# A change to a kernel

A Trainium2 kernel in Tile for eight cores. Each change is traced through the code before it is run; then its result is given, and at the end why.

## The inputs

From the reference program:

~~~python
D_MODEL = 1024
BATCH = 1
SEQ = 256
DEPTH = 1
RET_HEADS = 4
RET_DV = D_MODEL // RET_HEADS
RET_DK = RET_DV // 2
RET_CHUNK = 128
SC_WIDTH = D_MODEL
CONV_WIDTH = 3
NSA_DH = 64
NSA_HEADS = D_MODEL // NSA_DH
NSA_KV_HEADS = 4
NSA_HPG = NSA_HEADS // NSA_KV_HEADS
CMP_BLOCK = 32
CMP_STRIDE = 16
CMP_HIDDEN = 256
SLC_BLOCK = 64
N_SELECT = 16
WINDOW = 512
Q_CHUNK = 64
D_FF = ((8 * D_MODEL // 3 + 127) // 128) * 128
N_BRANCH = 3
EPS = 1e-6
NEG = -1e30
FORCE = 1e6
RET_QK_W = RET_HEADS * RET_DK
RET_V_W = RET_HEADS * RET_DV
NSA_Q_W = NSA_HEADS * NSA_DH
NSA_KV_W = NSA_KV_HEADS * NSA_DH
IN_SPLITS = (RET_QK_W, RET_QK_W, RET_V_W, RET_V_W, SC_WIDTH, SC_WIDTH, SC_WIDTH,
             NSA_Q_W, 6 * NSA_KV_W, 3 * NSA_HEADS, N_BRANCH * D_MODEL)
IN_WIDTH = sum(IN_SPLITS)
IN_OFFSETS = tuple(np.cumsum(IN_SPLITS)[:-1].tolist())
kernel_name = 'hybrid_retention_shortconv_nsa_block'
_drawn_inputs = setup_float32
def setup_float32(seed: int = 0) -> dict:
    key = jax.random.key(0)
    ks = jax.random.split(key, 17)
    nrm = jax.random.normal
    f32 = jnp.float32
    return {
        'x': nrm(ks[0], (BATCH, SEQ, D_MODEL), f32),
        'attn_norm_w': 1.0 + 0.02 * nrm(ks[1], (DEPTH, D_MODEL), f32),
        'w_in': nrm(ks[2], (DEPTH, D_MODEL, IN_WIDTH), f32) * D_MODEL ** -0.5,
        'ret_norm_w': 1.0 + 0.02 * nrm(ks[3], (DEPTH, RET_V_W), f32),
        'w_ret_out': nrm(ks[4], (DEPTH, RET_V_W, D_MODEL), f32) * RET_V_W ** -0.5,
        'sc_conv_w': nrm(ks[5], (DEPTH, CONV_WIDTH, SC_WIDTH), f32) * CONV_WIDTH ** -0.5,
        'w_sc_out': nrm(ks[6], (DEPTH, SC_WIDTH, D_MODEL), f32) * SC_WIDTH ** -0.5,
        'nsa_cmp_pos': 0.02 * nrm(ks[7], (DEPTH, 2, CMP_BLOCK, NSA_DH), f32),
        'nsa_cmp_w1': nrm(ks[8], (DEPTH, 2, CMP_BLOCK * NSA_DH, CMP_HIDDEN), f32) * (CMP_BLOCK * NSA_DH) ** -0.5,
        'nsa_cmp_w2': nrm(ks[9], (DEPTH, 2, CMP_HIDDEN, NSA_DH), f32) * CMP_HIDDEN ** -0.5,
        'w_nsa_out': nrm(ks[10], (DEPTH, NSA_Q_W, D_MODEL), f32) * NSA_Q_W ** -0.5,
        'w_mix_out': nrm(ks[11], (DEPTH, D_MODEL, D_MODEL), f32) * D_MODEL ** -0.5,
        'ffn_norm_w': 1.0 + 0.02 * nrm(ks[12], (DEPTH, D_MODEL), f32),
        'w_ffn_up': nrm(ks[13], (DEPTH, D_MODEL, 2 * D_FF), f32) * D_MODEL ** -0.5,
        'ffn_conv_w': nrm(ks[14], (DEPTH, CONV_WIDTH, 2 * D_FF), f32) * CONV_WIDTH ** -0.5,
        'w_ffn_down': nrm(ks[15], (DEPTH, D_FF, D_MODEL), f32) * D_FF ** -0.5,
        'final_norm_w': 1.0 + 0.02 * nrm(ks[16], (D_MODEL,), f32),
    }
def setup_float32(seed=0):
    import zlib
    import numpy as np
    out = dict(_drawn_inputs(seed))
    spreads = {}
    factors = {'ret_norm_w': 8.0, 'nsa_cmp_pos': 39.574, 'ffn_norm_w': 4.457, 'final_norm_w': 8.161}
    for name, (base, spread) in spreads.items():
        noise = np.random.default_rng([zlib.crc32(name.encode()), seed]).standard_normal(out[name].shape)
        drawn = base * np.exp(spread * noise) if base else spread * noise
        out[name] = __import__('jax').numpy.asarray(drawn.astype(out[name].dtype))
    for name, factor in factors.items():
        out[name] = (out[name] * factor).astype(out[name].dtype)
    return out
def setup_inputs():
    return {k: jnp.asarray(v).astype(jnp.bfloat16) for k, v in setup_float32(0).items()}
~~~

## The kernel

This version passes the check below. Lines that stand in the diff are not repeated here, as marked.

~~~python
import ml_dtypes
# ... lines 2 to 7 stand in the diff
AF = mybir.ActivationFunctionType
AX = mybir.AxisListType
ET = mybir.EngineType
C8 = ("core_a", "core_b", "hbm")
NEG = -1e30
EPS = 1e-6
def input_shard_spec():
    return {
        "w_ret_out": (None, None, C8),
        "w_sc_out": (None, None, C8),
        "w_nsa_out": (None, None, C8),
        "w_mix_out": (None, None, C8),
        "w_ffn_down": (None, None, C8),
        "sc_conv_w": (None, None, C8),
        "ret_norm_w": (None, C8),
        "ffn_norm_w": (None, C8),
        "final_norm_w": (C8,),
    }
def _tables():
    p = np.arange(128)
    t = np.arange(256, dtype=np.float64)
    theta = 10000.0 ** (-np.linspace(0.0, 1.0, 64))
    ang = theta[:, None] * t[None, :]
    cos = np.concatenate([np.cos(ang)] * 2, 0)
    sin = np.concatenate([np.sin(ang)] * 2, 0)
    perm = np.zeros((128, 128))
    for m in range(64):
        perm[m + 64, m] = -1.0
        perm[m, m + 64] = 1.0
    n = np.arange(16)
    cmask = np.zeros((128, 2, 16))
    any1 = np.zeros((128, 2))
    for tt in range(2):
        tok = tt * 128 + p
        cmask[:, tt, :] = np.where(16 * n[None, :] + 31 <= tok[:, None], 0.0, NEG)
        any1[:, tt] = tok >= 31
    cols = [cos, sin, perm, cmask.reshape(128, 32), any1]
    tab = np.concatenate(cols, 1)
    off, o = [], 0
    for c in cols:
        off.append(o)
        o += c.shape[1]
    lg = np.log1p(-(2.0 ** (-5.0 - np.arange(4, dtype=np.float64))))
    dt = np.zeros((4, 128, 384))
    q = np.arange(256)
    for h in range(4):
        rel0 = q[None, :] - p[:, None]
        d0 = np.where(rel0 >= 0, np.exp(lg[h] * np.maximum(rel0, 0)), 0.0)
        dt[h, :, 0:256] = d0
        dt[h, :, 256:384] = d0[:, 0:128]
    dt *= 128.0 ** -0.5
    return tab.astype(ml_dtypes.bfloat16), off, dt.astype(ml_dtypes.bfloat16)
MS = [(0, 128), (128, 128), (256, 96)]
WINDOW = 3.6
MANUAL = {ET.PE, ET.SP, ET.Pool, ET.DVE, ET.Activation}
def kernel(tc, ins, outs):
    nc = tc.nc
    tab_np, off, dt_np = _tables()
    tab_d = nc.inline_tensor(tab_np, name="tab")
    dt_d = nc.inline_tensor(dt_np, name="dtab")
    with (
        tc.sbuf_pool(name="sb", bufs=1) as sb,
        tc.psum_pool(name="pz", bufs=3) as pz_pool,
        tc.psum_pool(name="pq", bufs=5) as pq_pool,
    ):
        with tc.manual_schedule(engines=MANUAL):
            _body(tc, nc, ins, outs, tab_np.shape[1], off, tab_d, dt_d, sb, pz_pool, pq_pool)
def _body(tc, nc, ins, outs, tabw, off, tab_d, dt_d, sb, pz_pool, pq_pool):
    V, A, G, T, S = nc.vector, nc.scalar, nc.gpsimd, nc.tensor, nc.sync
    def st(shape, dt, name):
        return sb.tile(shape, dt, name=name)
    def psz(shape, dt=F):
        return pz_pool.tile(shape, dt, name="pz", tag="pz")
    def psq(shape, dt=F):
        return pq_pool.tile(shape, dt, name="pq", tag="pq")
    yall = [st([128, 8, 256], BF, f"yall{b}") for b in range(3)]
    mall = st([128, 8, 256], BF, "mall")
# ... lines 85 to 92 stand in the diff
    A.dma_start(out=xt[:, 1, :], in_=x[128:256, :])
    stA = st([8, 128], BF, "stA")
    A.dma_start(out=stA[:], in_=ins["attn_norm_w"][0].rearrange("(k p) -> k p", p=128))
# ... lines 96 to 104 stand in the diff
    def load(out, in_, cost, after=None):
        i = S.dma_start(out=out, in_=in_)
        tot = 0.0
        for nm, c in reversed(hist):
            tot += c
            if tot > WINDOW:
                tc.add_manual_dep(i.ins, nm, SYNC)
                break
# ... lines 113 to 140 stand in the diff
        load(w1[:, hf * 8:hf * 8 + 8, :], w1v[:, hf * 8:hf * 8 + 8, :], 1.55)
    w2 = st([128, 2, 64], BF, "w2")
# ... lines 143 to 156 stand in the diff
    oload("w_ret_out")
    oload("w_sc_out")
    oload("w_nsa_out")
    xo = st([128, 2, 128], BF, "xo")
    load(xo[:], x.rearrange("(t p) c -> p t c", p=128)[:, :, bass.ds(r * 128, 128)], 0.3)
    fnr = st([1, 128], BF, "fnr")
    load(fnr[:], ins["final_norm_w"][:].rearrange("(q f) -> q f", q=1), 0.1)
    oload("w_mix_out")
    wup = st([128, 8, 2, 352], BF, "wup")
    wupd = ins["w_ffn_up"][0].rearrange("(p k) n -> p k n", k=8)
    wdn = st([128, 3, 8, 128], BF, "wdn")
    wdnd = ins["w_ffn_down"][0].rearrange("(R c) n -> c R n", R=8)
    cosT = tab[:, off[0]:off[0] + 256]
    sinT = tab[:, off[1]:off[1] + 256]
    perm = tab[:, off[2]:off[2] + 128]
    cmask = tab[:, off[3]:off[3] + 32].rearrange("p (t n) -> p t n", t=2)
    any1 = tab[:, off[4]:off[4] + 2]
    mhalf = st([128, 2], F, "mhalf")
    ones = st([128, 128], BF, "ones")
    warm = st([128, 256], BF, "warm")
    V.memset(warm[:], 0.0)
    V.memset(ones[:], 1.0)
# ... lines 179 to 186 stand in the diff
    V.memset(cm4[:], 0.0)
    cm2 = st([128, 2, 256], BF, "cm2")
    V.memset(cm2[:], 0.0)
    uu = st([128, 3, 2, 258], BF, "uu")
    V.memset(uu[:, :, :, 0:2], 0.0)
    u = st([128, 258], BF, "scu")
    V.memset(u[:, 0:2], 0.0)
# ... lines 194 to 215 stand in the diff
                        compare_op=OP.is_ge, fill=NEG)
        ssq = st([128, 2, 2], F, "ssq")
        junk = st([128, 2, 1024], BF, "junk")
# ... lines 219 to 228 stand in the diff
                                   op0=OP.mult, op1=OP.mult, accum_out=ssq[:, t, 1:2])
# ... lines 230 to 242 stand in the diff
                    T.matmul(pt[:, k, t * 128:(t + 1) * 128], lhsT=xt[:, t, kk * 128:(kk + 1) * 128], rhs=dgx[:, t, :],
                             start=True, stop=True)
            for k in range(2):
                kk = k2 * 2 + k
                if k2 % 2 == 0:
# ... lines 248 to 297 stand in the diff
            PT[t] = st([128, 4 * (t + 1), 128], BF, f"PT{t}")
            nmx[t] = st([128, 4], F, f"nmx{t}")
            sums[t] = st([128, 4], F, f"sums{t}")
            cc_[t] = st([128, 2, 2], F, f"cc{t}")
# ... lines 302 to 313 stand in the diff
            V.tensor_tensor(out=cc_[t][:], in0=sums[t][:].rearrange("p (i b) -> p i b", i=2), in1=gat[:, t, :, 1:3], op=OP.mult)
# ... lines 315 to 381 stand in the diff
        V.tensor_copy(out=hx[:], in_=ph[:, :, 0:15])
        V.tensor_tensor(out=hu[:], in0=hx[:], in1=hx[:], op=OP.mult)
# ... lines 384 to 448 stand in the diff
                            in1=cmask[:, t:t + 1, 0:15].to_broadcast([128, 2, 15]), op=OP.add)
        nmc = st([128, 2, 2, 1], F, "nmc")
        smc = st([128, 2, 2, 1], F, "smc")
# ... lines 452 to 478 stand in the diff
                o = oT[i * 64:(i + 1) * 64, t * 128:(t + 1) * 128]
                first = True
                for b in range(2):
                    for kt in range(t + 1):
                        T.matmul(o, lhsT=vsw[:, kt, b * 64:(b + 1) * 64], rhs=PT[t][:, (i * 2 + b) * (t + 1) + kt, :],
                                 start=first, stop=False)
                        first = False
# ... lines 486 to 492 stand in the diff
        for m, (c0, n) in enumerate(MS):
# ... lines 494 to 523 stand in the diff
        warm_into(pm, 8)
        for t in range(2):
            T.matmul(pm[:, t * 128:(t + 1) * 128], lhsT=xo[:, t, :], rhs=ident2[:], start=(t == 0), stop=False)
        pfn = psq([128, 128])
        T.matmul(pfn[:], lhsT=ones[0:1, :], rhs=fnr[:], start=True, stop=True)
        fnw = st([128, 128], F, "fnw")
        A.copy(fnw[:], pfn[:])
        wm()
        for k in range(8):
            T.matmul(pm[:], lhsT=wout["w_mix_out"][:, k, :], rhs=mall[:, k, :], start=False, stop=(k == 7))
        xw = st([128, 256], BF, "xw")
        V.tensor_scalar(out=xw[:], in0=pm[:], scalar1=vech[:, 4:5], scalar2=None, op0=OP.mult)
        wx = send(xall, xw[:], 4)
        sq = st([128, 256], BF, "sq")
        A.activation(sq[:], pm[:], AF.Square, scale=0.5)
        xmine = st([128, 256], BF, "xmine")
        V.tensor_scalar(out=xmine[:], in0=pm[:], scalar1=0.5, scalar2=None, op0=OP.mult)
        pss = psq([128, 2])
        for t in range(2):
            T.matmul(pss[:, t:t + 1], lhsT=sq[:, t * 128:(t + 1) * 128], rhs=ones[:, 0:1], start=True, stop=True)
        ssm = st([128, 2], F, "ssm")
        V.tensor_copy(out=ssm[:], in_=pss[:])
        ws = send(ssall, ssm[:], 5, "R p f -> S p R f")
        for m, (c0, n) in enumerate(MS):
            load(wdn[0:n, m], wdnd[c0:c0 + n], 2.0, after=cc.last_trigger)
        wx()
        rbc = st([128, 256], F, "rbc")
        gt = st([128, 3, 256], BF, "gt")
        th = {}
        def up(m, av):
# ... lines 554 to 560 stand in the diff
        def ev(m, av, p):
            c = MS[m][1]
            V.tensor_tensor(out=uu[0:c, m, av, 2:258], in0=p[0:c, :], in1=rbc[0:c, :], op=OP.mult)
        def conv(m, av):
            c = MS[m][1]
            p = psq([128, 256])
            for tap in range(3):
                T.matmul(p[0:c, :], lhsT=dg[0:c, m, av, tap, 0:c], rhs=uu[0:c, m, av, tap:tap + 256], start=(tap == 0), stop=(tap == 2))
            return p
        def glu_a(m):
            c = MS[m][1]
            p = conv(m, 0)
            h = st([128, 256], F, f"fth{m}")
            A.activation(h[0:c, :], p[0:c, :], AF.Tanh, scale=0.5)
            V.scalar_tensor_tensor(out=h[0:c, :], in0=h[0:c, :], scalar=1.0, in1=p[0:c, :], op0=OP.add, op1=OP.mult)
            th[m] = h
        wg = [None] * 3
        def glu_v(m):
            c = MS[m][1]
            p = conv(m, 1)
            V.scalar_tensor_tensor(out=gt[0:c, m, :], in0=th[m][0:c, :], scalar=0.5, in1=p[0:c, :], op0=OP.mult, op1=OP.mult)
            wg[m] = send(gall[m], gt[0:c, m, :], 6 + m, "R p f -> S p R f")
        p00 = up(0, 0)
        ws()
        r2 = st([128, 2], F, "r2")
        V.tensor_reduce(out=r2[:], in_=ssall[:].rearrange("p r t -> p t r"), axis=AX.X, op=OP.add)
        rsqrt(r2[:], r2[:], 1.0 / 1024)
        dr = st([128, 2, 128], BF, "dr")
        for t in range(2):
            V.tensor_scalar(out=dr[:, t, :], in0=ident[:], scalar1=r2[:, t:t + 1], scalar2=None, op0=OP.mult)
        p01 = up(0, 1)
        pbc = psq([128, 256])
        for t in range(2):
            T.matmul(pbc[:, t * 128:(t + 1) * 128], lhsT=ones[:], rhs=dr[:, t, :], start=True, stop=True)
        A.copy(rbc[:], pbc[:])
        ev(0, 0, p00)
        ev(0, 1, p01)
        p10 = up(1, 0)
        ev(1, 0, p10)
        glu_a(0)
        p11 = up(1, 1)
        ev(1, 1, p11)
        glu_v(0)
        p20 = up(2, 0)
        ev(2, 0, p20)
        glu_a(1)
        p21 = up(2, 1)
        ev(2, 1, p21)
# ... lines 609 to 636 stand in the diff
~~~

## The check

Each version is built for the chip and then run in the instruction-level simulator with its race detector on. The run must end, and the outputs must be finite and agree with the reference within bounds. A version can fail by a data race, a semaphore race, a deadlock, NaN or inf, wrong values, a read of memory that it has not written, or a refusal by the build. The simulator fills memory that was never written with NaN and refuses most reads of bytes that still belong to an earlier tile. Tile gives a tile its slot at its first write; tiles of one tag take their slots in the order in which the code first writes them, while other ready work may be reordered; a deadlock over slots is found when the kernel is built. The race detector takes semaphore waits and drains, with what follows from them, as order. Queue order serves between TensorE's matmuls and transposes, except in the row-tile case below; on another engine it does not order a compute instruction's write after an earlier compute instruction's read, whatever the distance. It also counts as data races, when nothing orders them, two engines on one PSUM bank and 32-partition quadrant, reads included; two matmuls from different row tiles of one tiling mode into one bank and quadrant; and two Pool instructions in which different Q7 cores both read or both write the same 16 partitions, the cores being counted from each operand's start partition. A wait on an engine's compute instruction covers its earlier compute instructions. Most reads of SBUF or PSUM bytes last written under another tensor's name are refused, padding included.

## Change 1, to the kernel above

~~~diff
--- before.py
+++ after.py
@@ -2,6 +2,7 @@
 import numpy as np
 import concourse.bass as bass
 from concourse import mybir
+from concourse.replica_groups import get_cc_xor_peer_info
 BF = mybir.dt.bfloat16
 F = mybir.dt.float32
 OP = mybir.AluOpType
@@ -85,8 +86,16 @@
     xall = st([128, 8, 256], BF, "xall")
     ssall = st([128, 8, 2], F, "ssall")
     gall = [st([n, 8, 256], BF, f"gall{m}") for m, (_, n) in enumerate(MS)]
-    fall = st([128, 8, 130], F, "fall")
-    call = st([64, 8, 80], BF, "call")
+    fall = st([128, 8, 128], F, "fall")
+    fssall = st([128, 8, 2], F, "fssall")
+    kvx = st([128, 2, 256], BF, "kvx")
+    rqx = st([128, 2, 256], BF, "rqx")
+    bsx = st([128, 2, 12], F, "bsx")
+    scr = st([128, 256], BF, "scr")
+    sbx = st([128, 2, 256], BF, "sbx")
+    sgx = st([128, 2, 256], BF, "sgx")
+    cxx = st([64, 2, 80], BF, "cxx")
+    shared = yall + [mall, xall, ssall] + gall + [fall, fssall, kvx, rqx, bsx, scr, sbx, sgx, cxx]
     x = ins["x"][0]
     xt = st([128, 2, 1024], BF, "xt")
     S.dma_start(out=xt[:, 0, :], in_=x[0:128, :])
@@ -96,9 +105,10 @@
     r = S.partition_id()
     g = r // 2
     half = r % 2
-    vpid = V.partition_id()
-    vhalf = vpid % 2
-    vslot = (vpid // 2) * 2
+    vhalf = V.partition_id() % 2
+    ahalf = A.partition_id() % 2
+    def slot(t, h):
+        return t[:, bass.ds(h, 1), :].rearrange("p a b -> p (a b)")
     win = ins["w_in"][0].rearrange("(k p) n -> p k n", p=128)
     hist = []
     SYNC = mybir.DependencyInfo(mybir.DependencyClass.Sync, mybir.DependencyReason.DATA)
@@ -113,28 +123,27 @@
         if after is not None:
             tc.add_manual_dep(i.ins, after.ins.name, SYNC)
         hist.append((i.ins.name, cost))
-    def wload(name, offs, width):
-        w = st([128, 8, width * len(offs)], BF, name)
-        for i, o in enumerate(offs):
-            load(w[:, :, i * width:(i + 1) * width], win[:, :, bass.ds(o, width)], min(width, 128) / 128 * 1.46)
+    def wload(name, pieces):
+        w = st([128, 8, sum(n for _, n in pieces)], BF, name)
+        c = 0
+        for o, n in pieces:
+            load(w[:, :, c:c + n], win[:, :, bass.ds(o, n)], {6: 0.4, 64: 0.73, 128: 1.46, 256: 1.56}[n])
+            c += n
         return w
-    wkk = wload("wkk", [7168 + c * 256 + g * 64 for c in (2, 4)], 64)
-    wq = wload("wq", [6144 + r * 128], 128)
-    wkc = wload("wkc", [7168 + half * 256 + g * 64], 64)
+    wkv = wload("wkv", [(7168 + (2 + j) * 256 + half * 512 + g * 64, 64) for j in range(2)])
+    wq = wload("wq", [(6144 + r * 128, 128)])
+    wkc = wload("wkc", [(7168 + half * 256 + g * 64, 64), (8704 + r * 6, 6)])
     posr = st([32, 64], BF, "posr")
     load(posr[:], ins["nsa_cmp_pos"][0][bass.ds(half, 1)].rearrange("c l d -> l (c d)"), 0.1)
-    wkv = st([128, 8, 134], BF, "wkv")
-    for i, c in enumerate((3, 5)):
-        load(wkv[:, :, i * 64:i * 64 + 64], win[:, :, bass.ds(7168 + c * 256 + g * 64, 64)], 0.73)
-    load(wkv[:, :, 128:134], win[:, :, bass.ds(8704 + r * 6, 6)], 0.4)
-    tab = st([128, tabw], BF, "tab_s")
-    load(tab[:], tab_d[:], 0.6)
-    wrqk = wload("wrqk", [g * 128, 512 + g * 128], 128)
     stC = st([5, 128], BF, "stC")
     load(stC[0:1, :], ins["ret_norm_w"][:, :], 0.1)
     load(stC[1:4, :], ins["sc_conv_w"][0], 0.1)
     load(stC[4:5, :], ins["ffn_norm_w"][:, :], 0.1)
-    wrv = wload("wrv", [1024 + g * 256], 256)
+    wr = wload("wr", [(half * 512 + g * 128, 128)])
+    tab = st([128, tabw], BF, "tab_s")
+    load(tab[:], tab_d[:], 0.6)
+    wrv = wload("wrv", [(1024 + r * 128, 128)])
+    wsc = wload("wsc", [(4096 + half * 1024 + g * 256, 256)])
     w1 = st([128, 16, 256], BF, "w1")
     w1v = ins["nsa_cmp_w1"][0][bass.ds(half, 1)].rearrange("c (j p) h -> p (c j) h", p=128)
     for hf in range(2):
@@ -143,14 +152,14 @@
     load(w2[:], ins["nsa_cmp_w2"][0][bass.ds(half, 1)].rearrange("c (h p) d -> p (c h) d", p=128), 0.2)
     dT = st([128, 384], BF, "dT")
     load(dT[:], dt_d[:][bass.ds(g, 1)].rearrange("a p n -> p (a n)"), 0.3)
-    wrg = wload("wrg", [2048 + r * 128], 128)
-    wsc = wload("wsc", [3072 + i * 1024 + r * 128 for i in (1, 2, 0)], 128)
+    wsb = wload("wsb", [(3072 + g * 256 - half * 1024, 256)])
     wout = {}
     def oload(nme):
         w = st([128, 8, 128], BF, nme + "_s")
         load(w[:], ins[nme][0].rearrange("(p k) n -> p k n", k=8), 0.78)
         wout[nme] = w
-    wmg = wload("wmg", [8752 + i * 1024 + r * 128 for i in (0, 1, 2)], 128)
+    wmg = wload("wmg", [(8752 + half * 1024 + g * 256, 256)])
+    wmg2 = wload("wmg2", [(8752 + 2048 + r * 128, 128)])
     stB = st([6, 352], BF, "stB")
     for av in range(2):
         load(stB[av * 3:av * 3 + 3, :], ins["ffn_conv_w"][0][:, bass.ds(av * 2816 + r * 352, 352)], 0.1)
@@ -179,8 +188,7 @@
     V.memset(mhalf[:], -0.5)
     PcT = st([128, 2, 2, 128], BF, "PcT")
     V.memset(PcT[:], 0.0)
-    cx = st([64, 80], BF, "cx")
-    V.memset(cx[:], 0.0)
+    V.memset(cxx[:], 0.0)
     vc = st([128, 64], BF, "vc")
     V.memset(vc[:], 0.0)
     cm4 = st([128, 4, 128], BF, "cm4")
@@ -194,22 +202,29 @@
     ident = st([128, 128], BF, "ident")
     G.affine_select(out=ident[:], in_=ones[:], pattern=[[-1, 128]], base=0, channel_multiplier=1,
                     compare_op=OP.is_equal, fill=0.0)
-    def warmup(n):
-        p = psq([128, 256])
-        for _ in range(n):
-            T.matmul(p[:], lhsT=warm[:, 0:128], rhs=warm[:], start=True, stop=True)
     def rsqrt(dst, src, scale, eps=EPS):
         V.tensor_scalar(out=dst, in0=src, scalar1=scale, scalar2=eps, op0=OP.mult, op1=OP.add)
         G.tensor_tensor(out=dst, in0=dst, in1=mhalf[:, 0:dst.shape[1]], op=OP.pow)
     PAT = "R (x k) f -> S (R x) k f"
-    with tc.collective(replica_groups=[list(range(8))], sems=11,
-                       shared_outs=[t[:] for t in yall + [mall, xall, ssall] + gall + [fall, call]]) as cc:
+    with tc.collective(replica_groups=[list(range(8))], sems=18, shared_outs=[t[:] for t in shared]) as cc:
         sems = cc.sems
         def send(dst, src, i, pat=PAT, **kw):
             if pat is PAT:
                 kw = dict(sizes=dict(x=16))
             inc = cc.remote_dma_broadcast_einops(dst[:], src, remote_sem=sems[i], repeat=pat, **kw)
             return lambda: cc.wait_inc(sems[i], inc, acquire=[dst[:]])
+        def pair(dst, i, dst_of=None, src_of=None):
+            if dst_of is None:
+                def dst_of(h):
+                    return dst[:, h, :]
+            for arm in tc.SwitchCoreId([ET.Pool], n=512):
+                h = arm.logical % 2
+                peer = get_cc_xor_peer_info(arm.logical, 1, node_id_4=arm.node_id_4)
+                n_eng = bin(peer.peer_dma_mask).count("1")
+                assert n_eng == 16
+                cc.remote_dma(dst_of(h), (src_of or dst_of)(h), remote_sem=sems[i], pid=peer.peer_pid,
+                              routing_id=peer.peer_routing_id, dma_engine_mask=peer.peer_dma_mask)
+            return lambda: cc.wait_inc(sems[i], 16, acquire=[dst[:]])
         G.affine_select(out=cm4[:], in_=cm4[:], pattern=[[0, 4], [-1, 128]], base=0, channel_multiplier=1,
                         compare_op=OP.is_ge, fill=NEG)
         G.affine_select(out=cm2[:], in_=cm2[:], pattern=[[0, 2], [-1, 256]], base=128, channel_multiplier=1,
@@ -219,10 +234,23 @@
         rstd = st([128, 2], F, "rstd")
         dgx = st([128, 2, 128], BF, "dgx")
         vec = st([128, 8], F, "vec")
-        warmup(12)
+        def warm_into(p, n):
+            for _ in range(n):
+                wi = T.matmul(p[:], lhsT=warm[:, 0:128], rhs=warm[:], start=True, stop=True)
+            return wi
+        wp = psq([128, 256])
+        warm_into(wp, 10)
         pv = psq([128, 32], BF)
         T.transpose(pv[:, 0:8], stA[0:8, :], ident[0:8, 0:8])
-        warmup(5)
+        P, PT, nmx, sums, cc_, sview, banks = {}, {}, {}, {}, {}, {}, {}
+        banks[0] = [psq([128, 4, 128])]
+        banks[1] = [psq([128, 2, 256]) for _ in range(2)]
+        sview[0] = [banks[0][0][:, ib, :] for ib in range(4)]
+        sview[1] = [banks[1][ib // 2][:, ib % 2, :] for ib in range(4)]
+        T.matmul(banks[0][0][:], lhsT=ident[:], rhs=cm4[:], start=True, stop=False)
+        for i in range(2):
+            T.matmul(banks[1][i][:], lhsT=ident[:], rhs=cm2[:], start=True, stop=False)
+        warm_into(wp, 2)
         for t in range(2):
             A.activation(junk[:, t, 0:512], xt[:, t, 0:512], AF.Square, accum_out=ssq[:, t, 0:1])
             V.scalar_tensor_tensor(out=junk[:, t, 512:1024], in0=xt[:, t, 512:1024], scalar=1.0, in1=xt[:, t, 512:1024],
@@ -230,13 +258,13 @@
             V.tensor_scalar(out=rstd[:, t:t + 1], in0=ssq[:, t, 0:1], scalar1=ssq[:, t, 1:2], scalar2=1024.0 * EPS,
                             op0=OP.add, op1=OP.add)
             G.tensor_tensor(out=rstd[:, t:t + 1], in0=rstd[:, t:t + 1], in1=mhalf[:, 0:1], op=OP.pow)
+        for t in range(2):
+            V.tensor_scalar(out=dgx[:, t, :], in0=ident[:], scalar1=rstd[:, t:t + 1], scalar2=32.0, op0=OP.mult, op1=OP.mult)
             if t == 0:
                 V.tensor_copy(out=vec[:], in_=pv[:, 0:8])
-        for t in range(2):
-            V.tensor_scalar(out=dgx[:, t, :], in0=ident[:], scalar1=rstd[:, t:t + 1], scalar2=32.0, op0=OP.mult, op1=OP.mult)
         hT = st([128, 8, 256], BF, "hT")
         for k2 in range(4):
-            pt = psq([128, 2, 256])
+            pt = psz([128, 2, 256])
             for k in range(2):
                 kk = k2 * 2 + k
                 for t in range(2):
@@ -248,50 +276,41 @@
                     V.tensor_scalar(out=hT[:, kk, :], in0=pt[:, k, :], scalar1=vec[:, kk:kk + 1], scalar2=None, op0=OP.mult)
                 else:
                     A.activation(hT[:, kk, :], pt[:, k, :], AF.Copy, scale=vec[:, kk:kk + 1])
-        def warm_into(p, n):
-            for _ in range(n):
-                wi = T.matmul(p[:], lhsT=warm[:, 0:128], rhs=warm[:], start=True, stop=True)
-            return wi
-        def zT(w, c0, p=None):
+        def zT(w, c0, p=None, n=128):
             if p is None:
-                p = psz([128, 256])
+                p = psz([128, 256])[0:n, :]
             for k in range(8):
-                T.matmul(p[:], lhsT=w[:, k, c0:c0 + 128], rhs=hT[:, k, :], start=(k == 0), stop=(k == 7))
+                T.matmul(p, lhsT=w[:, k, c0:c0 + n], rhs=hT[:, k, :], start=(k == 0), stop=(k == 7))
             return p
-        def zN(w, c0, n, t, p):
-            for k in range(8):
-                T.matmul(p, lhsT=hT[:, k, t * 128:(t + 1) * 128], rhs=w[:, k, c0:c0 + n], start=(k == 0), stop=(k == 7))
+        def zpair(w):
+            p = psz([128, 2, 256])
+            for i in range(2):
+                zT(w, i * 128, p[:, i, :])
+            return p
+        zk = zT(wkv, 0)
+        A.copy(slot(kvx, ahalf), zk)
+        wkvx = pair(kvx, 11)
+        ident2 = st([128, 128], BF, "ident2")
+        G.tensor_scalar(out=ident2[:], in0=ident[:], scalar1=2.0, scalar2=0.0, op0=OP.mult, op1=OP.add)
+        zq = zT(wq, 0)
+        qT = st([64, 2, 256], BF, "qT")
+        A.mul(qT[:, 0, :], zq[0:64, :], 0.125)
+        V.tensor_scalar(out=qT[:, 1, :], in0=zq[64:128, :], scalar1=0.125, scalar2=None, op0=OP.mult)
         pp_pos = psq([128, 32], BF)
         T.transpose(pp_pos[0:64, :], posr[:], ident[0:32, 0:32])
         posT = st([128, 32], F, "posT")
         V.tensor_copy(out=posT[0:64, :], in_=pp_pos[0:64, :])
-        ident2 = st([128, 128], BF, "ident2")
-        G.tensor_scalar(out=ident2[:], in0=ident[:], scalar1=2.0, scalar2=0.0, op0=OP.mult, op1=OP.add)
-        P, PT, nmx, sums, cc_, sview, banks = {}, {}, {}, {}, {}, {}, {}
-        banks[0] = [psq([128, 4, 128])]
-        banks[1] = [psq([128, 2, 256]) for _ in range(2)]
-        sview[0] = [banks[0][0][:, ib, :] for ib in range(4)]
-        sview[1] = [banks[1][ib // 2][:, ib % 2, :] for ib in range(4)]
-        zk = zT(wkk, 0)
-        ksw = st([64, 2, 256], BF, "ksw")
-        A.copy(ksw[:, 0, :], zk[0:64, :])
-        A.copy(ksw[:, 1, :], zk[64:128, :])
-        zq = zT(wq, 0)
-        qT = st([64, 2, 256], BF, "qT")
-        A.mul(qT[:, 0, :], zq[0:64, :], 0.125)
-        V.tensor_scalar(out=qT[:, 1, :], in0=zq[64:128, :], scalar1=0.125, scalar2=None, op0=OP.mult)
-        T.matmul(banks[0][0][:], lhsT=ident[:], rhs=cm4[:], start=True, stop=False)
-        for i in range(2):
-            T.matmul(banks[1][i][:], lhsT=ident[:], rhs=cm2[:], start=True, stop=False)
-        zc = psz([128, 256])
-        for k in range(8):
-            T.matmul(zc[0:64, :], lhsT=wkc[:, k, :], rhs=hT[:, k, :], start=(k == 0), stop=(k == 7))
+        zc = zT(wkc, 0, n=70)
+        gz = st([128, 256], BF, "gz")
+        A.copy(gz[64:70, :], zc[64:70, :])
         blk = st([128, 16, 15], BF, "blk")
-        for par in range(2):
+        def mkblk(par):
             src = zc[0:64, :]
             sv = bass.AP(src.tensor, src.offset + par, [src.ap[0], [2, 16], [16, 15]])
             pvw = posT[0:64, :].rearrange("d (j l) -> d j l", l=2)[:, :, par:par + 1]
             V.tensor_tensor(out=blk[par * 64:par * 64 + 64], in0=sv, in1=pvw.to_broadcast([64, 16, 15]), op=OP.add)
+        mkblk(0)
+        wkvx()
         for t in range(2):
             nk = 128 * (t + 1)
             P[t] = st([128, 4, nk], BF, f"P{t}")
@@ -302,12 +321,12 @@
             for ib in range(4):
                 i, b = ib // 2, ib % 2
                 last = ib == 3 or (t == 1 and ib == 1)
-                T.matmul(sview[t][ib], lhsT=qT[:, i, t * 128:(t + 1) * 128], rhs=ksw[:, b, 0:nk], start=False, stop=last)
+                T.matmul(sview[t][ib], lhsT=qT[:, i, t * 128:(t + 1) * 128], rhs=kvx[0:64, b, 0:nk], start=False, stop=last)
             for n, bk in enumerate(banks[t]):
                 w = 4 // len(banks[t])
                 V.tensor_reduce(out=nmx[t][:, n * w:n * w + w], in_=bk[:], axis=AX.X, op=OP.max, negate=True)
-        def exps(t):
-            for ib in range(4):
+        def exps(t, ibs=range(4)):
+            for ib in ibs:
                 A.activation(P[t][:, ib, :], sview[t][ib], AF.Exp, bias=nmx[t][:, ib:ib + 1], accum_out=sums[t][:, ib:ib + 1])
         def pscale(t):
             V.reciprocal(out=sums[t][:], in_=sums[t][:])
@@ -315,67 +334,78 @@
             for ib in range(4):
                 V.tensor_scalar(out=P[t][:, ib, :], in0=P[t][:, ib, :], scalar1=cc_[t][:, ib // 2, ib % 2:ib % 2 + 1],
                                 scalar2=None, op0=OP.mult)
-        exps(0)
+        pvt = psq([128, 2, 128], BF)
+        for kt in range(2):
+            for b in range(2):
+                T.transpose(pvt[:, kt, b * 64:(b + 1) * 64], kvx[64:128, b, kt * 128:(kt + 1) * 128], ident[64:128, 64:128])
+        pgt = psq([128, 3, 8], BF)
+        for t in range(2):
+            T.transpose(pgt[:, t, 0:6], gz[64:70, t * 128:(t + 1) * 128], ident[64:70, 64:70])
+        T.transpose(pgt[:, 2, 0:5], stC[:], ident[0:5, 0:5])
+        zr = zT(wr, 0)
+        gat = st([128, 2, 2, 3], F, "gat")
         vsw = st([128, 2, 128], BF, "vsw")
-        gat = st([128, 2, 2, 3], F, "gat")
-        pvv = psz([128, 2, 134])
-        for t in range(2):
-            zN(wkv, 0, 134, t, pvv[:, t, :])
-        A.activation(gat[:].rearrange("p t i b -> p t (i b)"), pvv[:, :, 128:134], AF.Tanh, scale=0.5)
-        A.copy(vsw[:], pvv[:, :, 0:128])
+        exps(0, (0, 1))
+        raw = st([128, 256], BF, "raw")
+        A.copy(raw[:], zr)
+        exps(0, (2, 3))
+        A.activation(gat[:].rearrange("p t i b -> p t (i b)"), pgt[:, 0:2, 0:6], AF.Tanh, scale=0.5)
+        A.copy(vsw[:], pvt[:])
         exps(1)
-        V.tensor_scalar(out=gat[:], in0=gat[:], scalar1=0.5, scalar2=0.5, op0=OP.mult, op1=OP.add)
-        for t in range(2):
-            V.tensor_scalar(out=gat[:, t, :, 0], in0=gat[:, t, :, 0], scalar1=any1[:, t:t + 1], scalar2=None, op0=OP.mult)
-        pscale(0)
-        zqk = [zT(wrqk, n * 128) for n in range(2)]
-        pv2 = psq([128, 8], BF)
-        T.transpose(pv2[:, 0:5], stC[:], ident[0:5, 0:5])
+        mkblk(1)
         vec2 = st([128, 5], F, "vec2")
         vech = st([128, 5], F, "vech")
-        V.tensor_copy(out=vec2[:], in_=pv2[:, 0:5])
-        V.tensor_scalar(out=vech[:], in0=vec2[:], scalar1=0.5, scalar2=None, op0=OP.mult)
+        V.tensor_copy(out=vec2[:], in_=pgt[:, 2, 0:5])
         dgs = st([128, 3, 128], BF, "dgs")
         for tap in range(3):
             G.tensor_scalar(out=dgs[:, tap, :], in0=ident[:], scalar1=vec2[:, 1 + tap:2 + tap], scalar2=1.0,
                             op0=OP.mult, op1=OP.mult)
-        raw = [st([128, 256], BF, f"raw{n}") for n in range(2)]
-        t1 = [st([128, 256], F, f"rt1{n}") for n in range(2)]
-        t2 = [st([128, 256], F, f"rt2{n}") for n in range(2)]
-        rot = [st([128, 256], BF, f"rot{n}") for n in range(2)]
-        for n in range(2):
-            A.copy(raw[n][:], zqk[n][:])
-            V.tensor_tensor(out=t1[n][:], in0=zqk[n][:], in1=cosT, op=OP.mult)
-        pscale(1)
+        t1 = st([128, 256], F, "rt1")
+        t2 = st([128, 256], F, "rt2")
+        V.tensor_tensor(out=t1[:], in0=raw[:], in1=cosT, op=OP.mult)
+        rv = st([128, 2, 128], BF, "rv")
+        prv = psz([128, 2, 128])
+        psw = psq([128, 256])
+        for t in range(2):
+            for k in range(8):
+                T.matmul(prv[:, t, :], lhsT=hT[:, k, t * 128:(t + 1) * 128], rhs=wrv[:, k, :], start=(k == 0), stop=(k == 7))
+            if t == 0:
+                T.matmul(psw[:], lhsT=perm, rhs=raw[:], start=True, stop=True)
+        A.copy(rv[:], prv[:])
+        V.tensor_tensor(out=t2[:], in0=psw[:], in1=sinT, op=OP.mult)
+        V.tensor_tensor(out=slot(rqx, vhalf), in0=t1[:], in1=t2[:], op=OP.add)
+        wrq = pair(rqx, 12)
+        V.tensor_scalar(out=gat[:], in0=gat[:], scalar1=0.5, scalar2=0.5, op0=OP.mult, op1=OP.add)
+        for t in range(2):
+            V.tensor_scalar(out=gat[:, t, :, 0], in0=gat[:, t, :, 0], scalar1=any1[:, t:t + 1], scalar2=None, op0=OP.mult)
+        pscale(0)
+        V.tensor_scalar(out=vech[:], in0=vec2[:], scalar1=0.5, scalar2=None, op0=OP.mult)
+        wrq()
+        pscx = zpair(wsc)
+        scs = st([128, 256], BF, "scs")
+        A.copy(scs[:], slot(pscx, 1 - ahalf))
+        wscr = pair(scr, 14, lambda h: scr[:], lambda h: scs[:])
         ptp = psq([128, 4, 128], BF)
         for ib in range(4):
             T.transpose(ptp[:, ib, :], P[0][:, ib, :], ident[:])
         A.copy(PT[0][:], ptp[:])
-        rv = st([128, 2, 256], BF, "rv")
-        for t in range(2):
-            p = psz([128, 256])
-            zN(wrv, 0, 256, t, p[:])
-            A.copy(rv[:, t, :], p[:])
-        psw = [psq([128, 256]) for _ in range(2)]
-        for n in range(2):
-            T.matmul(psw[n][:], lhsT=perm, rhs=raw[n][:], start=True, stop=True)
-        for n in range(2):
-            V.tensor_tensor(out=t2[n][:], in0=psw[n][:], in1=sinT, op=OP.mult)
-            V.tensor_tensor(out=rot[n][:], in0=t1[n][:], in1=t2[n][:], op=OP.add)
-        ptq = [psq([128, 4, 128], BF) for _ in range(2)]
-        for i in range(2):
-            for b in range(2):
-                for kt in range(2):
-                    T.transpose(ptq[i][:, b * 2 + kt, :], P[1][:, i * 2 + b, kt * 128:(kt + 1) * 128], ident[:])
-        A.copy(PT[1][:, 0:4, :], ptq[0][:])
+        pS = psq([128, 384])
+        T.matmul(pS[:, 0:256], lhsT=rqx[:, 1, 0:128], rhs=rqx[:, 0, :], start=True, stop=True)
+        T.matmul(pS[:, 256:384], lhsT=rqx[:, 1, 128:256], rhs=rqx[:, 0, 128:256], start=True, stop=True)
+        pscale(1)
+        sT = st([128, 384], BF, "sT")
+        V.tensor_tensor(out=sT[:], in0=pS[:], in1=dT[:], op=OP.mult)
+        wscr()
+        V.tensor_tensor(out=u[:, 2:258], in0=slot(pscx, vhalf), in1=scr[:], op=OP.mult)
         ph = psz([128, 2, 16])
         for h in range(2):
             for j in range(16):
                 T.matmul(ph[:, h, 0:15], lhsT=w1[:, j, h * 128:(h + 1) * 128], rhs=blk[:, j, :],
                          start=(j == 0), stop=(j == 15))
-        pS = psq([128, 384])
-        T.matmul(pS[:, 0:256], lhsT=rot[1][:, 0:128], rhs=rot[0][:], start=True, stop=True)
-        T.matmul(pS[:, 256:384], lhsT=rot[1][:, 128:256], rhs=rot[0][:, 128:256], start=True, stop=True)
+        po = psq([128, 2, 128])
+        T.matmul(po[:, 0, :], lhsT=sT[:, 0:128], rhs=rv[:, 0, :], start=True, stop=True)
+        T.matmul(po[:, 1, :], lhsT=sT[:, 128:256], rhs=rv[:, 0, :], start=True, stop=False)
+        T.matmul(po[:, 1, :], lhsT=sT[:, 256:384], rhs=rv[:, 1, :], start=False, stop=True)
         hx = st([128, 2, 15], F, "hx")
         hu = st([128, 2, 15], F, "hu")
         hb = st([128, 2, 15], BF, "hb")
@@ -384,65 +414,59 @@
         V.tensor_scalar(out=hu[:], in0=hu[:], scalar1=0.044715, scalar2=1.0, op0=OP.mult, op1=OP.add)
         V.tensor_tensor(out=hu[:], in0=hu[:], in1=hx[:], op=OP.mult)
         A.activation(hu[:], hu[:], AF.Tanh, scale=0.7978845608028654)
-        sT = st([128, 384], BF, "sT")
-        V.tensor_tensor(out=sT[:], in0=pS[:], in1=dT[:], op=OP.mult)
+        bst = st([128, 2, 6], F, "bst")
+        for t in range(2):
+            V.bn_stats(out=bst[:, t, :], in_=po[:, t, :])
+        V.tensor_copy(out=slot(bsx, vhalf), in_=bst[:].rearrange("p t s -> p (t s)"))
         V.tensor_scalar(out=hu[:], in0=hu[:], scalar1=0.5, scalar2=0.5, op0=OP.mult, op1=OP.add)
         V.tensor_tensor(out=hb[:], in0=hu[:], in1=hx[:], op=OP.mult)
-        V.tensor_copy(out=PT[1][:, 4:8, :], in_=ptq[1][:])
-        zg = zT(wrg, 0)
+        wbs = pair(bsx, 13)
+        ptq = [psq([128, 4, 128], BF) for _ in range(2)]
+        for i in range(2):
+            for b in range(2):
+                for kt in range(2):
+                    T.transpose(ptq[i][:, b * 2 + kt, :], P[1][:, i * 2 + b, kt * 128:(kt + 1) * 128], ident[:])
+        psb = psz([128, 2, 256])
+        zT(wsb, 0, psb[:, 0, :])
         pk = psq([128, 128])
         for h in range(2):
             T.matmul(pk[0:64, 0:15], lhsT=w2[:, h, :], rhs=hb[:, h, :], start=(h == 0), stop=(h == 1))
         for h in range(2):
             T.matmul(pk[0:15, 64:128], lhsT=hb[:, h, :], rhs=w2[:, h, :], start=(h == 0), stop=(h == 1))
-        A.copy(cx[:, 0:15], pk[0:64, 0:15])
-        A.copy(cx[0:15, 16:80], pk[0:15, 64:128])
-        wc = send(call, cx[:], 10, "R p f -> S p R f")
-        rth = st([128, 256], F, "rth")
-        sgT = st([128, 256], F, "sgT")
-        A.activation(rth[:], zg[:], AF.Tanh, scale=0.5)
+        A.copy(cxx[:, bass.ds(ahalf, 1), 0:15].rearrange("p a b -> p (a b)"), pk[0:64, 0:15])
+        A.copy(cxx[0:15, bass.ds(ahalf, 1), 16:80].rearrange("p a b -> p (a b)"), pk[0:15, 64:128])
+        wc = pair(cxx, 10)
+        A.copy(PT[1][:, 0:4, :], ptq[0][:])
+        V.tensor_copy(out=PT[1][:, 4:8, :], in_=ptq[1][:])
+        zT(wsb, 128, psb[:, 1, :])
+        sbs = st([128, 256], BF, "sbs")
+        A.copy(sbs[:], slot(psb, 1 - ahalf))
+        A.copy(slot(sbx, ahalf), slot(psb, ahalf))
+        wbs()
         rmv = st([128, 2, 2], F, "rmv")
         rr = st([128, 2], F, "rr")
         yr = st([128, 2, 128], BF, "yr")
-        po = [psq([128, 256]) for _ in range(2)]
-        T.matmul(po[0][:], lhsT=sT[:, 0:128], rhs=rv[:, 0, :], start=True, stop=True)
-        T.matmul(po[1][:], lhsT=sT[:, 128:256], rhs=rv[:, 0, :], start=True, stop=False)
-        T.matmul(po[1][:], lhsT=sT[:, 256:384], rhs=rv[:, 1, :], start=False, stop=True)
-        bst = [st([128, 6], F, f"bst{t}") for t in range(2)]
-        for t in range(2):
-            V.bn_stats(out=bst[t][:], in_=po[t][:])
-        for t in range(2):
-            V.bn_aggr(out=rmv[:, t, :], in_=bst[t][:])
+        for t in range(2):
+            V.bn_aggr(out=rmv[:, t, :], in_=bsx[:, :, t * 6:t * 6 + 6])
         rsqrt(rr[:], rmv[:, :, 1], 1.0)
-        V.scalar_tensor_tensor(out=sgT[:], in0=rth[:], scalar=1.0, in1=zg[:], op0=OP.add, op1=OP.mult)
-        for t in range(2):
-            V.tensor_scalar(out=yr[:, t, :], in0=po[t][:, bass.ds(vhalf * 128, 128)], scalar1=rmv[:, t, 0:1],
+        wsbx = pair(sbx, 15, src_of=lambda h: sbs[:])
+        for t in range(2):
+            V.tensor_scalar(out=yr[:, t, :], in0=po[:, t, :], scalar1=rmv[:, t, 0:1],
                             scalar2=rr[:, t:t + 1], op0=OP.subtract, op1=OP.mult)
+        wc()
+        V.tensor_copy(out=vc[0:15, :], in_=cxx[0:15, 1, 16:80])
         ymine = [st([128, 256], BF, f"ym{b}") for b in range(3)]
         wy = [None] * 3
-        zcc = zT(wsc, 0)
-        scs = st([128, 256], F, "scs")
-        A.copy(scs[:], zcc[:])
-        zx = zT(wsc, 128)
-        V.tensor_tensor(out=u[:, 2:258], in0=scs[:], in1=zx[:], op=OP.mult)
-        pyr = psq([128, 256], BF)
-        for t in range(2):
-            T.transpose(pyr[:, t * 128:(t + 1) * 128], yr[:, t, :], ident[:])
-        V.scalar_tensor_tensor(out=ymine[2][:], in0=pyr[:], scalar=vech[:, 0:1], in1=sgT[:], op0=OP.mult, op1=OP.mult)
-        wc()
-        wy[2] = send(yall[2], ymine[2][:], 2)
-        kcT = st([64, 15], BF, "kcT")
-        V.tensor_copy(out=kcT[:], in_=call[:, bass.ds(vslot, 1), 0:15].rearrange("p a b -> p (a b)"))
-        V.tensor_copy(out=vc[0:15, :], in_=call[0:15, bass.ds(vslot + 1, 1), 16:80].rearrange("p a b -> p (a b)"))
+        sc_ps = psq([128, 2, 2, 16])
+        for t in range(2):
+            for i in range(2):
+                T.matmul(sc_ps[:, t, i, 0:15], lhsT=qT[:, i, t * 128:(t + 1) * 128], rhs=cxx[:, 0, 0:15], start=True, stop=True)
         pcv = psq([128, 256])
         for tap in range(3):
             T.matmul(pcv[:], lhsT=dgs[:, tap, :], rhs=u[:, tap:tap + 256], start=(tap == 0), stop=(tap == 2))
-        cvs = st([128, 256], F, "cvs")
-        A.copy(cvs[:], pcv[:])
-        sc_ps = psq([128, 2, 2, 16])
-        for t in range(2):
-            for i in range(2):
-                T.matmul(sc_ps[:, t, i, 0:15], lhsT=qT[:, i, t * 128:(t + 1) * 128], rhs=kcT[:], start=True, stop=True)
+        pyr = psq([128, 256], BF)
+        for t in range(2):
+            T.transpose(pyr[:, t * 128:(t + 1) * 128], yr[:, t, :], ident[:])
         scm = st([128, 2, 2, 15], F, "scm")
         for t in range(2):
             V.tensor_tensor(out=scm[:, t], in0=sc_ps[:, t, :, 0:15],
@@ -452,27 +476,31 @@
         V.tensor_reduce(out=nmc[:], in_=scm[:], axis=AX.X, op=OP.max, negate=True)
         V.tensor_tensor(out=scm[:], in0=scm[:], in1=nmc[:].to_broadcast([128, 2, 2, 15]), op=OP.add)
         A.activation(scm[:], scm[:], AF.Exp)
-        zb = zT(wsc, 256)
-        V.tensor_tensor(out=ymine[1][:], in0=zb[:], in1=cvs[:], op=OP.mult)
+        wsbx()
+        rth = st([128, 256], F, "rth")
+        sgT = st([128, 256], F, "sgT")
+        A.activation(rth[:], sbx[:, 1, :], AF.Tanh, scale=0.5)
+        V.tensor_tensor(out=ymine[1][:], in0=pcv[:], in1=sbx[:, 0, :], op=OP.mult)
         wy[1] = send(yall[1], ymine[1][:], 1)
+        V.scalar_tensor_tensor(out=sgT[:], in0=rth[:], scalar=1.0, in1=sbx[:, 1, :], op0=OP.add, op1=OP.mult)
+        V.scalar_tensor_tensor(out=ymine[2][:], in0=pyr[:], scalar=vech[:, 0:1], in1=sgT[:], op0=OP.mult, op1=OP.mult)
+        wy[2] = send(yall[2], ymine[2][:], 2)
         V.tensor_reduce(out=smc[:], in_=scm[:], axis=AX.X, op=OP.add)
         V.reciprocal(out=smc[:], in_=smc[:])
         V.tensor_tensor(out=smc[:], in0=smc[:], in1=gat[:, :, :, 0:1], op=OP.mult)
         Pc = st([128, 2, 2, 15], BF, "Pc")
         V.tensor_tensor(out=Pc[:], in0=scm[:], in1=smc[:].to_broadcast([128, 2, 2, 15]), op=OP.mult)
-        sg = st([128, 3, 256], F, "sg")
         names = ("w_nsa_out", "w_sc_out", "w_ret_out")
-        mgcol = {2: 0, 1: 1, 0: 2}
-        def gate(b):
-            z = zT(wmg, mgcol[b] * 128)
-            return A.activation(sg[:, b, :], z[:], AF.Tanh, scale=0.5)
-        gate(2)
+        pmg = zpair(wmg)
+        sgs = st([128, 256], BF, "sgs")
+        A.activation(sgs[:], slot(pmg, 1 - ahalf), AF.Tanh, scale=0.5)
+        A.activation(slot(sgx, ahalf), slot(pmg, ahalf), AF.Tanh, scale=0.5)
+        wsg = pair(sgx, 16, src_of=lambda h: sgs[:])
         pct = psq([128, 2, 2, 128], BF)
         for t in range(2):
             for i in range(2):
                 T.transpose(pct[0:15, t, i, :], Pc[:, t, i, :], ident[:])
         V.tensor_copy(out=PcT[0:15], in_=pct[0:15])
-        gate(1)
         oT = psq([128, 256])
         for i in range(2):
             for t in range(2):
@@ -486,7 +514,10 @@
                 T.matmul(o, lhsT=vc[:], rhs=PcT[:, t, i, :], start=False, stop=True)
         A.copy(ymine[0][:], oT[:])
         wy[0] = send(yall[0], ymine[0][:], 0)
-        gi = gate(0)
+        zg2 = zT(wmg2, 0)
+        sg0 = st([128, 256], F, "sg0")
+        gi = A.activation(sg0[:], zg2, AF.Tanh, scale=0.5)
+        sgv = (sg0[:], sgx[:, 1, :], sgx[:, 0, :])
         load(wup[:, :, 0, :], wupd[:, :, bass.ds(r * 352, 352)], 2.2, after=gi)
         fcw = st([128, 3, 6], F, "fcw")
         pf = psq([128, 3, 16], BF)
@@ -494,30 +525,31 @@
             T.transpose(pf[0:n, m, 0:6], stB[:, c0:c0 + n], ident[0:6, 0:6])
         V.tensor_copy(out=fcw[:, 0:2, :], in_=pf[:, 0:2, 0:6])
         V.tensor_copy(out=fcw[0:96, 2, :], in_=pf[0:96, 2, 0:6])
+        wsg()
+        mb = {}
+        def oproj(b):
+            p = psq([128, 256])
+            for k in range(8):
+                T.matmul(p[:], lhsT=wout[names[b]][:, k, :], rhs=yall[b][:, k, :], start=(k == 0), stop=(k == 7))
+            t_ = st([128, 256], F, f"mb{b}")
+            V.scalar_tensor_tensor(out=t_[:], in0=sgv[b], scalar=1.0, in1=p[:], op0=OP.add, op1=OP.mult)
+            mb[b] = t_
+        wy[1]()
+        oproj(1)
+        wy[2]()
+        oproj(2)
+        V.tensor_tensor(out=mb[2][:], in0=mb[2][:], in1=mb[1][:], op=OP.add)
+        wy[0]()
+        oproj(0)
+        mmine = st([128, 256], BF, "mmine")
+        V.tensor_tensor(out=mmine[:], in0=mb[0][:], in1=mb[2][:], op=OP.add)
+        wm = send(mall, mmine[:], 3)
         dg = st([128, 3, 2, 3, 128], BF, "dg")
         for m, (c0, c) in enumerate(MS):
             for av in range(2):
                 for tap in range(3):
                     V.tensor_scalar(out=dg[0:c, m, av, tap, 0:c], in0=ident[0:c, 0:c],
                                     scalar1=fcw[0:c, m, av * 3 + tap:av * 3 + tap + 1], scalar2=None, op0=OP.mult)
-        mb = {}
-        def oproj(b):
-            p = psq([128, 256])
-            for k in range(8):
-                T.matmul(p[:], lhsT=wout[names[b]][:, k, :], rhs=yall[b][:, k, :], start=(k == 0), stop=(k == 7))
-            t_ = st([128, 256], F, f"mb{b}")
-            V.scalar_tensor_tensor(out=t_[:], in0=sg[:, b, :], scalar=1.0, in1=p[:], op0=OP.add, op1=OP.mult)
-            mb[b] = t_
-        wy[2]()
-        oproj(2)
-        wy[1]()
-        oproj(1)
-        V.tensor_tensor(out=mb[2][:], in0=mb[2][:], in1=mb[1][:], op=OP.add)
-        wy[0]()
-        oproj(0)
-        mmine = st([128, 256], BF, "mmine")
-        V.tensor_tensor(out=mmine[:], in0=mb[0][:], in1=mb[2][:], op=OP.add)
-        wm = send(mall, mmine[:], 3)
         pm = psz([128, 256])
         wi = warm_into(pm, 10)
         load(wup[:, :, 1, :], wupd[:, :, bass.ds(2816 + r * 352, 352)], 2.2, after=wi)
@@ -554,7 +586,7 @@
             c0, n = MS[m]
             p = psz([128, 256])
             if m == 0 and av == 0:
-                warm_into(p, 14)
+                warm_into(p, 7)
             for k in range(8):
                 T.matmul(p[0:n, :], lhsT=wup[:, k, av, c0:c0 + n], rhs=xall[:, k, :], start=(k == 0), stop=(k == 7))
             return p
@@ -609,28 +641,41 @@
         glu_v(1)
         glu_a(2)
         glu_v(2)
-        pd = psq([128, 2, 128])
-        for t in range(2):
-            T.matmul(pd[:, t, :], lhsT=xmine[:, t * 128:(t + 1) * 128], rhs=ident[:], start=(t == 0), stop=False)
+        pd = [psq([128, 128]) for _ in range(2)]
+        for t in range(2):
+            T.matmul(pd[t][:], lhsT=xmine[:, t * 128:(t + 1) * 128], rhs=ident[:], start=True, stop=False)
         for m, (c0, n) in enumerate(MS):
             wg[m]()
             for t in range(2):
                 for k in range(8):
-                    T.matmul(pd[:, t, :], lhsT=gall[m][:, k, t * 128:(t + 1) * 128], rhs=wdn[0:n, m, k, :],
-                             start=False, stop=(m == 2 and t == 1 and k == 7))
-        pay = st([128, 130], F, "pay")
-        payss = pay[:, 128:130]
+                    T.matmul(pd[t][:], lhsT=gall[m][:, k, t * 128:(t + 1) * 128], rhs=wdn[0:n, m, k, :],
+                             start=False, stop=(m == 2 and k == 7))
+        pay = st([128, 128], F, "pay")
+        payb = pay[:].bitcast(BF).rearrange("p (t f) -> p t f", t=2)
+        fss = st([128, 2], F, "fss")
         fj = st([128, 2, 128], F, "fj")
         for t in range(2):
-            A.activation(fj[:, t, :], pd[:, t, :], AF.Square, accum_out=payss[:, t:t + 1])
-        V.tensor_tensor(out=pay[:, 0:128].bitcast(BF).rearrange("p (t f) -> p t f", t=2), in0=pd[:],
-                        in1=fnw[:].unsqueeze(1).to_broadcast([128, 2, 128]), op=OP.mult)
+            A.activation(fj[:, t, :], pd[t][:], AF.Square, accum_out=fss[:, t:t + 1])
+        wfs = send(fssall, fss[:], 17, "R p f -> S p R f")
+        for t in range(2):
+            V.tensor_tensor(out=payb[:, t, :], in0=pd[t][:], in1=fnw[:], op=OP.mult)
         wf = send(fall, pay[:], 9, "R p f -> S p R f")
+        wfs()
+        fr = st([128, 2], F, "fr")
+        V.tensor_reduce(out=fr[:], in_=fssall[:].rearrange("p r t -> p t r"), axis=AX.X, op=OP.add)
+        rsqrt(fr[:], fr[:], 1.0 / 1024)
         wf()
-    fr = st([128, 2], F, "fr")
-    V.tensor_reduce(out=fr[:], in_=fall[:, :, 128:130].rearrange("p r t -> p t r"), axis=AX.X, op=OP.add)
-    rsqrt(fr[:], fr[:], 1.0 / 1024)
     ob = st([128, 2, 8, 128], BF, "ob")
-    for t in range(2):
-        V.tensor_scalar(out=ob[:, t], in0=fall[:, :, t * 64:(t + 1) * 64].bitcast(BF), scalar1=fr[:, t:t + 1], scalar2=None, op0=OP.mult)
-        (A if t == 0 else S).dma_start(out=outs[0][0][t * 128:(t + 1) * 128, :], in_=ob[:, t].rearrange("p r f -> p (r f)"))
+    def scaled(eng, t, q):
+        src = fall[:, q * 4:q * 4 + 4, t * 64:(t + 1) * 64].bitcast(BF)
+        dst = ob[:, t, q * 4:q * 4 + 4, :]
+        if eng is A:
+            A.activation(dst, src, AF.Copy, scale=fr[:, t:t + 1])
+        else:
+            V.tensor_scalar(out=dst, in0=src, scalar1=fr[:, t:t + 1], scalar2=None, op0=OP.mult)
+        (A if eng is A else S).dma_start(out=outs[0][0][t * 128:(t + 1) * 128, q * 512:(q + 1) * 512],
+                                         in_=dst.rearrange("p r f -> p (r f)"))
+    scaled(V, 0, 0)
+    scaled(A, 1, 0)
+    scaled(V, 0, 1)
+    scaled(V, 1, 1)
~~~

### Trace

1. Hunks in order.
- Import of `get_cc_xor_peer_info`.
- `fall` shrinks to `[128, 8, 128]`. `fssall`, `kvx`, `rqx`, `bsx`, `scr`, `sbx`, `sgx`, `cxx` are new shared tiles.
- `ahalf` and `slot` added.
- `wload` takes pieces. `wkv`, `wkc` (70 columns), `wr`, `wrv`, `wsc`, `wsb`, `wmg` are divided between the two cores of a pair.
- `sems=18`; `pair` sends by `remote_dma` on sems 10 to 16; sem 17 carries `fssall`.
- Mask matmuls move early; `pt` moves from tag `pq` to `pz`.
- K/V, compressed q, gates, retention, short convolution and merge gates are exchanged. New PSUM tiles include `pvt`, `pgt`, `pscx`, `psb`, `pmg`, and `pd` becomes two tiles.
- `oproj` order and the tail change.

2. Weight widths. `wkc` is 64 + 6 = 70 columns and `zT(wkc, 0, n=70)` reads exactly 70. `wkv` is 2×64 = 128. `wsc`, `wsb`, `wmg` are 256, read at 0 and 128 by `zpair` or the two `zT(wsb, ...)` calls. The cost dictionary holds 6, 64, 128 and 256, and no other width is passed. Columns and widths agree.

3. Section offsets. With half 0, `wr` starts at g·128 (retention q); with half 1 at 512 + g·128 (k). `wsc` starts at 4096 or 5120, `wsb` at 3072 + g·256 or 2048 + g·256, `wmg` at 8752 or 9776. In `wkv`, half 0 takes sections 2 and 3, half 1 takes 4 and 5. Thus `kvx[0:64, b]` is K and `kvx[64:128, b]` is V for branch b.

4. Pair semaphores: can a wait be met by a different increment? The indices are kvx 11, rqx 12, bsx 13, scr 14, cxx 10, sbx 15, sgx 16, each used once. Each arm asserts `n_eng == 16` and each wait is for 16. The broadcasts use 0 to 9 and 17. No index is shared, and 18 covers 0 to 17.

5. Bytes before first read. `kvx`, both halves: own half by `A.copy(slot(kvx, ahalf), zk)`, peer half before `wkvx()`. `cxx` has `V.memset(cxx[:], 0.0)` and then two written blocks; the send moves all 80 columns, initialised. `vc[0:15]` reads `cxx[0:15, 1, 16:80]` after `wc()`. `scr` is filled wholly by the peer's `scs` before `wscr()`. `bsx` receives 12 floats per half, two sets of 6. `fssall` is read after `wfs()`. Each has a writer under its own name.

6. Pool tag `pq`, five slots: is there a cycle? First writes are wp, pv, banks0, banks1 twice: five. `pp_pos` needs wp's slot, which has no reader and ends with TensorE's two later warm matmuls, already issued. `pvt` takes pv's, freed by the `vec` copy. `pgt` takes `pp_pos`'s, freed by the `posT` copy. `psw` needs a free slot: `exps(0)` on ScalarE frees banks0 and depends only on the scores and `zr`, both earlier on TensorE. At `pk`, live tiles are `po`, two `ptq`, `pk`, with `pS` ending at `sT`. ScalarE copies `pk` before `ptq[0]`; four are live, so no cycle.

7. Tag `pz`, three slots. `zc` lives until `mkblk(1)`, beside `zr` and `prv`. `pscx` can take `zr`'s slot, freed by the `raw` copy. `pscx`, `ph`, `psb` are then three, with `zc` and `prv` gone. `mkblk(1)` precedes the `rqx` send in VectorE order and needs no later TensorE result. No hang appears.

8. Two engines on one bank. `pscx` is read by ScalarE for `scs` and by VectorE for `u`; `zc` by ScalarE at partitions 64 to 69 and VectorE at 0 to 63. Is the former ordered? The Tile bank tracker serialises same-bank pairs of two engines within one tensor, and the latter falls in different quadrants as well. These close.

9. Now TensorE against itself, in the new transposes. `pvt` is written by four transposes of `kvx[64:128, ...]`, K = 64 at row 64: one row tile throughout. `pp_pos` is a tile of its own, K = 32 at row 0.

10. `pgt = psq([128, 3, 8], BF)` is 48 bytes per partition, one bank. Its writers are:
`T.transpose(pgt[:, t, 0:6], gz[64:70, t * 128:(t + 1) * 128], ident[64:70, 64:70])` for t = 0 and 1, then
`T.transpose(pgt[:, 2, 0:5], stC[:], ident[0:5, 0:5])`.
The first two contract 6 partitions starting at 64, so the row tile is 32 rows at 64. The third contracts 5 partitions starting at 0: 32 rows at 0. All three write 128 output partitions, so the tile mode is the same and all four quadrants are shared.

11. Does something order the third after the first two? They are adjacent on TensorE, with no instruction between. The third's inputs are `stC`, from a DMA, and `ident`, from Pool; neither waits for the `gz` transposes. The readers (`gat` activation, `vec2` copy) come after all three. Disjoint columns do not help: the Trainium skill's PSUM page says different row tiles may not access one PSUM bank at the same time and that software must synchronise them, and reports collisions measured for it. Its tensor engine page says row groups that differ run concurrently in the array. Tile gives two TensorE instructions queue order only, which is not enough across row tiles of one tiling mode in one bank and quadrant.

12. How did the earlier code stand here? `stC` had its own tile `pv2`, and the gate columns came from `zN(wkv, ...)` with K = 128 over `hT`. The merging into `pgt` is what puts two row tiles in one bank. In the remaining places, `pf` transposes `stB[:, ...]` at row 0 only, and `sc_ps` uses `qT` at row 0 only. `pk`, `po`, `pS` contract 128 rows.

13. Other possible values faults: transposes of 2-byte elements pair slots. Six is even; five zeroes column 5 of `pgt[:, 2]`, never read, since the reader takes `0:5`. In the tail, `pd[t]` starts each bank with `start=True` and stops at m = 2, k = 7; each t has its own bank. No fault there.

14. Weighing. No build cycle or unwritten read is found. The API of `remote_dma` and `SwitchCoreId` cannot be settled from the printed lines. The certain fault is in `pgt`: row tiles 64 and 0 of one mode write one bank and the same quadrants with nothing between them but queue order, on every core. The forecast is that the race detector reports the `stC` transpose against the `gz` transposes.

Verdict before the run: it fails with a data race (chance of passing: 10 in 100).

### Result

The version failed with a data race.

~~~text
concourse.bass_interp.WorkerRaceCondition: Worker process crashed during simulation: 7 (exit code 1), 8 (exit code 1)
Worker 7 raised bass_rust.PsumBankConflict: PSUM bank conflict (core 6): PE WRITE(pq_863) and the earlier PE WRITE(pq_863) both use PSUM bank 7, partitions 0-31, and nothing orders them: the earlier instruction is PE instruction #142 and engine PE is only synchronized with PE instructions through #114. PSUM collision: two Tensor Engine matmuls from different row tiles (stationary operands at SBUF partitions 64 and 0, tiling mode 32x128) write the same PSUM bank quadrant (partitions 0-127 and 0-127) without ordering. The PE array runs different row tiles of one tiling mode concurrently; on trn2 [cut]
Prior Instruction I-865 :  PE Matmult out=[dt.bfloat16@pq_863_set+8:[[24, 128], [1, 6]]] in=[dt.bfloat16@ident_205_set+8256:[[128, 6], [1, 6]], dt.bfloat16@gz_832_set+16512:[[256, 6], [1, 128]]] start_tensor_calc=True stop_tensor_calc=True is_transpose=True tile_size=(32, 128) tile_position=(64, 0) ldweights=False  layer=timed_kernel
Current Instruction I-866 :  PE Matmult out=[dt.bfloat16@pq_863_set+16:[[24, 128], [1, 5]]] in=[dt.bfloat16@ident_205_set:[[128, 5], [1, 5]], dt.bfloat16@stC_144_set:[[128, 5], [1, 128]]] start_tensor_calc=True stop_tensor_calc=True is_transpose=True tile_size=(32, 128) tile_position=(0, 0) ldweights=False  layer=timed_kernel
Prior Instruction Traceback:
File "kernel.py", line 75, in kernel
_body(tc, nc, ins, outs, tab_np.shape[1], off, tab_d, dt_d, sb, pz_pool, pq_pool)
File "kernel.py", line 343, in _body
T.transpose(pgt[:, t, 0:6], gz[64:70, t * 128:(t + 1) * 128], ident[64:70, 64:70])
~~~

## Trying a fix

Steps 10 and 11 found it: in bank 7, I-865 (`gz`, row tile 64) and I-866 (`stC`, row tile 0), both mode 32x128, write `pq_863` unordered. Starting `gz` at partition 0 gives all three transposes one row tile without another `pq` slot. No other printed tile mixes them.

~~~diff
--- before.py
+++ after.py
@@ -303,5 +303,5 @@
         zc = zT(wkc, 0, n=70)
         gz = st([128, 256], BF, "gz")
-        A.copy(gz[64:70, :], zc[64:70, :])
+        A.copy(gz[0:6, :], zc[64:70, :])
         blk = st([128, 16, 15], BF, "blk")
         def mkblk(par):
@@ -341,5 +341,5 @@
         pgt = psq([128, 3, 8], BF)
         for t in range(2):
-            T.transpose(pgt[:, t, 0:6], gz[64:70, t * 128:(t + 1) * 128], ident[64:70, 64:70])
+            T.transpose(pgt[:, t, 0:6], gz[0:6, t * 128:(t + 1) * 128], ident[0:6, 0:6])
         T.transpose(pgt[:, 2, 0:5], stC[:], ident[0:5, 0:5])
         zr = zT(wr, 0)
~~~

All writers of `pgt` now contract rows that start at partition 0, so queue order serves between them. The move from 64 to 0 follows `A.copy(ksw[:, 1, :], zk[64:128, :])` of the passing version, and the identity slice matches that of `pf`. Tiles, slots and byte totals stay as they were. The risk left is a later fault that the early stop hid, most likely in the pair sends, the dynamic slots or the tail. Chance of passing: 76 in 100.

The patched version passed the check.

The pass confirms that one row tile for all three transposes into `pgt` removes the conflict and that no second fault that the check can find was hidden behind it; the patched version was not run on a chip. It cures the fault: queue order now suffices, with no added wait or slot.

## Why change 1 failed

The deciding rule stands in the check and in the message: queue order does not serve across row tiles of one tiling mode in one bank and quadrant. The PSUM page of the Trainium skill agrees. Before the change, `stC` had its own tile `pv2`, and the gate columns came from the K = 128 products of `zN(wkv, ...)`, so they used no row tile at 64.

The chip's results can suffer too: the PSUM page reports error 1004 from four fp32 columns and silently wrong sums at one or two. Those counts are of fp32 columns, while the writers here are bf16 transposes, so they do not tell which of the two this code would meet.

The trace in hindsight. The forecast before the first run was right. Steps 10 and 11 decided it.

Step 1 is false in "compressed q": `cxx` carries the compressed K and V, while q and the NSA gate columns in `gz` stay on their own core. Step 3 is false in "`wsc` starts at 4096 or 5120" and "`wmg` at 8752 or 9776": both starts add g·256, as in `4096 + half * 1024 + g * 256`. Step 6 is false in "depends only on the scores and `zr`": `exps` also takes `bias=nmx[t]`, which VectorE's `tensor_reduce` writes.

Step 14's doubt over the `remote_dma` and `SwitchCoreId` API is eased by the patched version, which passed with those lines unchanged.

To carry over. When a change merges small transposes or matmuls into one PSUM tile, compare the start partitions of their stationary operands: different row tiles of one tiling mode in one bank and quadrant need real ordering, which queue order and disjoint columns do not give.
